# A change to a kernel

A Trainium2 kernel in raw Bass. Each change is traced through the code before it is run; then its result is given, and at the end why.

## The inputs

From the reference program:

~~~python
D_MODEL = 1024
BATCH = 1
SEQ = 128
DEPTH = 2
DEC_BATCH = 1
DEC_SEQ = 512
PAST_LEN = 128
GRID_W = 64
POOL_WINDOWS = (2, 4, 8, 16)
POOL_GROUP = 128
POOL_WIDTH = POOL_GROUP * len(POOL_WINDOWS)
N_HEADS = 8
QK_NOPE = 64
QK_ROPE = 32
QK_HEAD = QK_NOPE + QK_ROPE
V_HEAD = 64
Q_RANK = 384
KV_RANK = 256
ATTN_WIDTH = N_HEADS * V_HEAD
MIX_WIDTH = POOL_WIDTH + ATTN_WIDTH
IN_WIDTH = POOL_WIDTH + Q_RANK + KV_RANK + QK_ROPE
N_EXPERTS = 16
N_GROUPS = 4
EXPERTS_PER_GROUP = N_EXPERTS // N_GROUPS
TOP_K = 2
D_EXPERT = 256
ROPE_BASE = 10000.0
EPS = 1e-6
Q_BLOCK = 128
kernel_name = 'hybrid_pool_mla_moe_diffusion_step'
_drawn_inputs = setup_inputs
def setup_inputs(seed: int = 0) -> dict:
    key = jax.random.key(seed)
    ks = jax.random.split(key, 32)
    def nrm(k, shape, s):
        return jax.random.normal(k, shape, jnp.float32) * s
    def gain(k, shape):
        return 1.0 + 0.05 * jax.random.normal(k, shape, jnp.float32)
    return {
        'x_prompt': nrm(ks[0], (BATCH, SEQ, D_MODEL), 1.0),
        'x_sample': nrm(ks[1], (DEC_BATCH, DEC_SEQ, D_MODEL), 1.0),
        'cache_ckv': nrm(ks[2], (DEC_BATCH, DEPTH, PAST_LEN, KV_RANK), 1.0),
        'cache_krope': nrm(ks[3], (DEC_BATCH, DEPTH, PAST_LEN, QK_ROPE), 1.0),
        'c': nrm(ks[4], (DEC_BATCH, D_MODEL), 1.0),
        'c_ctx': nrm(ks[5], (D_MODEL,), 1.0),
        'ada_w': nrm(ks[6], (DEPTH, D_MODEL, 6 * D_MODEL), 0.5 * D_MODEL ** -0.5),
        'ada_b': nrm(ks[7], (DEPTH, 6 * D_MODEL), 0.02),
        'norm1_g': gain(ks[8], (DEPTH, D_MODEL)),
        'norm2_g': gain(ks[9], (DEPTH, D_MODEL)),
        'w_in': nrm(ks[10], (DEPTH, D_MODEL, IN_WIDTH), D_MODEL ** -0.5),
        'pool_w': nrm(ks[11], (DEPTH, len(POOL_WINDOWS), POOL_GROUP, POOL_GROUP), POOL_GROUP ** -0.5),
        'pool_scale': gain(ks[12], (DEPTH, POOL_WIDTH)),
        'q_a_norm_g': gain(ks[13], (DEPTH, Q_RANK)),
        'w_uq': nrm(ks[14], (DEPTH, Q_RANK, N_HEADS * QK_HEAD), Q_RANK ** -0.5),
        'kv_a_norm_g': gain(ks[15], (DEPTH, KV_RANK)),
        'w_ukv': nrm(ks[16], (DEPTH, KV_RANK, N_HEADS * (QK_NOPE + V_HEAD)), KV_RANK ** -0.5),
        'q_norm_g': gain(ks[17], (DEPTH, QK_HEAD)),
        'k_norm_g': gain(ks[18], (DEPTH, QK_HEAD)),
        'w_out': nrm(ks[19], (DEPTH, MIX_WIDTH, D_MODEL), MIX_WIDTH ** -0.5),
        'router_w': nrm(ks[20], (D_MODEL, N_EXPERTS), D_MODEL ** -0.5),
        'router_b': nrm(ks[21], (N_EXPERTS,), 0.01),
        'w_gate': nrm(ks[22], (DEPTH, N_EXPERTS, D_MODEL, D_EXPERT), D_MODEL ** -0.5),
        'w_up': nrm(ks[23], (DEPTH, N_EXPERTS, D_MODEL, D_EXPERT), D_MODEL ** -0.5),
        'w_down': nrm(ks[24], (DEPTH, N_EXPERTS, D_EXPERT, D_MODEL), D_EXPERT ** -0.5),
    }
def setup_inputs(seed=0):
    import zlib
    import numpy as np
    out = dict(_drawn_inputs(seed))
    spreads = {}
    factors = {'cache_ckv': 2.916,
     'cache_krope': 5.507,
     'q_a_norm_g': 6.488,
     'q_norm_g': 8.0,
     'k_norm_g': 8.0}
    for name, (base, spread) in spreads.items():
        noise = np.random.default_rng([zlib.crc32(name.encode()), seed]).standard_normal(out[name].shape)
        drawn = base * np.exp(spread * noise) if base else spread * noise
        out[name] = jnp.asarray(drawn.astype(out[name].dtype))
    for name, factor in factors.items():
        out[name] = (out[name] * factor).astype(out[name].dtype)
    return out
~~~

## The kernel

This version passes the check below. Parts that the changes do not touch are left out, as marked.

~~~python
from contextlib import ExitStack
import numpy as np
import concourse.bass as bass
from concourse import mybir
F32 = mybir.dt.float32
F16 = mybir.dt.float16
I32 = mybir.dt.int32
U32 = mybir.dt.uint32
ALU = mybir.AluOpType
ACT = mybir.ActivationFunctionType
AX = mybir.AxisListType
P = 128
DEPTH = 2
D = 1024
DC = D // P
SEQ, DEC = 128, 512
NT = (SEQ + DEC) // P
NTOK = NT * P
GRID_W = 64
# ... lines 20 to 23 left out
NOPE, ROPE, VH = 64, 32, 64
QH = NOPE + ROPE
QR, KVR = 384, 256
QC, KC = QR // P, KVR // P
INW = POOLW + QR + KVR + ROPE
NE, EG, GE = 16, 4, 4
# ... lines 30 to 37 left out
HALF = 512
CH = 32
NSTEP = 19
TILES = [(c_ * CH, CH) for c_ in range(P // CH)]
QUEUE = [0, 1, 1, 2]
FIRST_CHUNKS = P // CH
NSTEP_MIN = 2 * NTOK // P
NCHUNK = FIRST_CHUNKS * NSTEP
NQ = 3
# ... lines 47 to 54 stand in the diff
USED_0 = 4
EARLY = [[0, 1], list(range(NT))]
# ... lines 57 to 63 left out
PW = GAP + SEQ + GAP + DEC + GAP
CTX0, LAT0 = GAP, GAP + SEQ + GAP
# ... lines 66 to 82 left out
def constants():
    cols, at = [], {}
    def put(name, a):
        full = np.zeros((P, a.shape[1]), np.float32)
        full[:a.shape[0]] = a
        at[name] = (sum(c.shape[1] for c in cols), a.shape[1])
        cols.append(full)
# ... lines 90 to 101 left out
    row = np.repeat(np.arange(rows), GRID_W).astype(np.float32)
# ... lines 103 to 113 left out
    put("edge", np.tile(edge.reshape(1, -1), (P, 1)))
    i = np.arange(P)
    def half(name, a):
        full = np.zeros((P, a.shape[1] + a.shape[1] % 2), np.float16)
        full[:, :a.shape[1]] = a
        put(name, full.view(np.float32))
    half("upto", i[:, None] <= i[None, :])
    half("ones16", np.ones((P, P)))
    half("row", np.tile(i[None, :] + 1, (P, 1)))
    half("step", np.tile(np.arange(NSTEP)[None], (P, 1)))
    half("token", np.arange(NT)[None] * P + i[:, None])
    put("ones", np.ones((P, P), np.float32))
    put("lower", np.tile((i[:4, None] > i[None, :4]).astype(np.float32).reshape(1, -1), (P, 1)))
    half("chunk", np.tile(np.arange(NCHUNK)[None], (P, 1)))
# ... lines 128 to 137 stand in the diff
                pool_scale, q_a_norm_g, w_uq, kv_a_norm_g, w_ukv, q_norm_g, k_norm_g, w_out, router_w, router_b,
                w_gate, w_up, w_down, consts, y_prompt, y_sample, new_ckv, new_krope, const_at):
    es = ExitStack()
    with es:
        def sb(name, shape, dt=F32):
            return es.enter_context(nc.sbuf_tensor(name, shape, dt))
        def sem(name):
            return es.enter_context(nc.semaphore(name))
        x = sb("x", [P, NT, D])
        actT = sb("actT", [P, DC, NTOK])
        big = sb("big", [P, 39552])
# ... lines 149 to 160 left out
        mask16 = sb("mask16", [P, NT, NE], F16)
# ... lines 162 to 182 left out
        fin_s = sb("fin", [P, NE + 1], I32)
        def k_(name):
            a, n = const_at[name]
            return cst[:, a:a + n]
        def k16(name):
            return k_(name).bitcast(F16)
        ident = k_("ident")
        def view(t, lo, shape):
            n = int(np.prod(shape))
            v = t[:, lo:lo + n]
            if len(shape) == 2:
                return v.rearrange("p (a b) -> p a b", b=shape[1])
            if len(shape) == 3:
                return v.rearrange("p (a b c) -> p a b c", b=shape[1], c=shape[2])
            return v
        def at(lo, *shape):
            return view(big, lo, shape)
# ... lines 200 to 245 left out
        gate = at(37504, 2, D)
# ... lines 247 to 253 left out
        fin, n_more_s = fin_s[:, 0:NE], fin_s[:, NE:NE + 1]
        def slot_of(e):
            return PLACES[e % RING]
# ... lines 257 to 260 left out
        def landed(l, e):
            return 16 * (NE * l + e + 1)
        rt = 28672
# ... lines 264 to 277 left out
        least = view(big, rt + 160, (NE, NTOK // CH))
        nb = view(big, rt + 1670, (NE,))
# ... lines 280 to 296 left out
        idx = big[:, 35600:35600 + NSTEP].bitcast(U32)
        eland = big[:, 35620:35620 + NQ * NSTEP].bitcast(I32)
        eslot = big[:, 35700:35700 + NQ * NSTEP].bitcast(I32)
        is_ctx = big[:, 35780:35780 + NSTEP]
        is_ctx1 = big[:, 35800:35801]
        slot_0 = big[:, rt + 2710:rt + 2713].bitcast(F16)[:, 0:NT]
        slot_p = big[:, rt + 2690:rt + 2695].bitcast(F16)
        slot_q = big[:, rt + 2700:rt + 2705].bitcast(F16)
        onep = big[:, rt + 2840:rt + 3480].bitcast(F16).rearrange("p (j n) -> p j n", n=P)
        oneb = big[:, rt + 3480:rt + 3480 + 2 * NT * NSTEP // 2].bitcast(F16).rearrange("p (j n) -> p j n", n=NSTEP)
        part_l = [view(big, rt + 3700 + P * i, (P,)) for i in range(2)]
        slot_a = big[:, rt + 3610:rt + 3620].bitcast(U32)
# ... lines 309 to 323 stand in the diff
        slot_e = big[:, 37396:37396 + 2 * NT].bitcast(U32)
        lim = big[:, 37406:37407]
# ... lines 326 to 329 left out
        def early_rows_of(l, t, w):
# ... lines 331 to 333 left out
            if l == 0:
                return at(0, D) if i == 1 else at(22016 + (i - 2) * D, D)
# ... lines 336 to 344 left out
        pair = [es.enter_context(nc.psum_tensor(f"pair{i}", [P, 2 * HALF], F32)) for i in range(2)]
# ... lines 346 to 355 left out
        pos_f = a7[:, 320:320 + (NT_FIRST + 1) * NE].rearrange("p (t e) -> p t e", e=NE)
        pos_all = o6[:, 384:384 + (NT + 1) * NE].rearrange("p (t e) -> p t e", e=NE)
        rows_f, rows_g = pair[1][:, HALF:HALF + 1], pair[1][:, HALF + 1:HALF + 2]
        rows_list = a7[:, 400:400 + NSTEP]
# ... lines 360 to 365 left out
        mod_rows = nc.dram_tensor("mod_rows", [len(GROUPS), 2, 2 * D], F32, kind="Internal").ap()
# ... lines 367 to 374 left out
        ld_gate, ld_sg = sem("ld_gate"), sem("ld_sg")
        ada_used, ada_mm, ada_ev, ada_col, ada_cs = (sem(n) for n in ("ada_used", "ada_mm", "ada_ev", "ada_col", "ada_cs"))
        mod_st = sem("mod_st")
        ld_wg, ld_wu, ld_wd = sem("ld_wg"), sem("ld_wu"), sem("ld_wd")
# ... lines 379 to 389 left out
        dv, pl = sem("dve_chain"), sem("pool_chain")
# ... lines 391 to 393 left out
        r_one = lsem("r_one", 4)
        r_pe1, r_idx = lsem("r_pe1", 3), lsem("r_idx", 3)
# ... lines 396 to 413 left out
        op_mm, op_g, op_x = (lsem(n, 2 * NT) for n in ("op_mm", "op_g", "op_x"))
# ... lines 415 to 420 left out
        moe_in = [sem(f"g_in_{l}") for l in range(DEPTH)]
# ... lines 422 to 429 left out
        def _(sp):
# ... lines 431 to 443 left out
            def load_layer(l, expert_done):
# ... lines 445 to 462 left out
                if l > 0:
                    used, b_st = by_layer[l - 1][9:11]
                    n_more = sp.value_load(n_more_s[0:1, 0:1], min_val=NSTEP_MIN - 1, max_val=NSTEP - 1)
                    steps = sp.value_load(fin[0:1, 12:13], min_val=1, max_val=NSTEP)
                    sp.wait_ge(b_st, n_more * 16)
# ... lines 468 to 493 left out
            sp.dma_start(rb[:, :], router_b.rearrange("(a e) -> a e", a=1).broadcast_to([P, NE])).then_inc(ld_route, 16)
            rest = y_rows[NSTEP_MIN * P:, :].rearrange("(t p) (a n) -> p t a n", p=P, n=P)
            sp.wait_ge(ld_cond, 16 * 4)
            for t in range(NSTEP - NSTEP_MIN):
                sp.dma_start(rest[:, t], ident.unsqueeze(1).broadcast_to([P, DC, P])).then_inc(y_fill, 16)
            for l in range(DEPTH):
# ... lines 500 to 510 left out
                def spread(dst, gi, lo, count):
                    for c2 in range(2):
                        row = mod_rows[gi, c2, lo:lo + D].rearrange("(a n) -> a n", a=1)
                        sp.dma_start(dst[:, c2, :], row.broadcast_to([P, D])).then_inc(count, 16)
# ... lines 515 to 545 left out
                sp.dma_start(vw.gain, norm2_g[l].rearrange("(a n) -> a n", a=1).broadcast_to([P, D])).then_inc(ld_sg, 16)
                b_t, b_ta, b_td, b_sil, b_act, b_at, b_atc, b_sel, b_yd, used, b_st, b_end, *w_s = by_layer[l]
                def load_gate(e):
# ... lines 549 to 551 left out
                    if e > 0:
                        sp.wait_ge(ld_wg, landed(l, e - 1))
                    sp.dma_start(wg[slot_of(e)], w_gate[l, e].rearrange("(p k) n -> p (k n)", k=DC)).then_inc(ld_wg, 16)
                    return steps if e >= RING else None
                def load_up(e, steps):
                    if e >= RING:
                        sp.wait_ge(used, used_in(steps, 3))
                    if e > 0:
                        sp.wait_ge(ld_wu, landed(l, e - 1))
                    sp.dma_start(wu[slot_of(e)], w_up[l, e].rearrange("(p k) n -> p (k n)", k=DC)).then_inc(ld_wu, 16)
                def load_down(e, steps):
                    if e >= RING:
                        sp.wait_ge(used, used_in(steps, 5))
                    if e > 0:
                        sp.wait_ge(ld_wd, landed(l, e - 1))
                    sp.dma_start(wd[slot_of(e)][:, :, :], w_down[l, e].rearrange("(k p) n -> p k n", p=P)).then_inc(ld_wd, 16)
# ... lines 568 to 571 left out
                def expert_done(e):
                    steps = sp.value_load(fin[0:1, e:e + 1], min_val=1, max_val=NSTEP)
# ... lines 574 to 579 stand in the diff
                load_expert(1)
# ... lines 581 to 590 stand in the diff
                load_down(2, None)
# ... lines 592 to 597 stand in the diff
                load_down(4, None)
                sp.wait_ge(r_fin, L(r_fin) + 1)
# ... lines 600 to 604 left out
            for t in range(NT):
# ... lines 606 to 609 left out
                else:
# ... lines 611 to 613 left out
                    sp.dma_start(dst[:, HALF:D], x[:, t, HALF:D]).then_inc(out_done, 16)
            sp.wait_ge(out_done, (DEPTH + NT + 1) * 16)
        @block.tensor
        def _(pe):
# ... lines 618 to 623 left out
            def ada_step(gi, k):
# ... lines 625 to 644 left out
                if k == DC - 1:
                    pe.wait_ge(ada_used, gi * DC + DC)
                    pe.sem_inc(ada_mm, 1)
# ... lines 648 to 655 left out
            def early_rows(l):
                pe.wait_ge(e_tc, early_of(l + 1))
                for t in EARLY[l]:
                    if t == 4:
                        pe.wait_ge(c_x, passed(c_x, l) + 1)
                    for n in range(2):
                        dst, cols = early_bank(t)[n], slice(n * HALF, (n + 1) * HALF)
# ... lines 663 to 676 left out
            for l in range(DEPTH):
# ... lines 678 to 708 left out
                def in_part(t, part):
# ... lines 710 to 716 left out
                    if t == 0:
                        pe.wait_ge(ld_win[part], (l + 1) * 16)
                    lo, n, to = ((0, QR, 0), (QR, KVR + ROPE, HALF))[part]
# ... lines 720 to 724 left out
                def pool_in(n, part):
# ... lines 726 to 731 left out
                    to, t0, cols = ((0, P, DEC), (HALF, 0, P))[part]
# ... lines 733 to 959 left out
                def first_rows():
                    pe.wait_ge(r_one, L(r_one) + 1)
                    pe.wait_ge(op_g, L(op_g) + 2 * NT - 2)
# ... lines 963 to 974 left out
                for j in range(2 * NT):
# ... lines 976 to 978 left out
                    if j >= 4:
                        pe.wait_ge(op_g, L(op_g) + j - 3)
# ... lines 981 to 1005 left out
                pe.wait_ge(op_g, L(op_g) + 2 * NT - 2)
# ... lines 1007 to 1010 left out
                def all_places():
                    pe.wait_ge(r_mask, L(r_mask) + 2)
                    mm(pos_all[:, 0:NT, :], k16("upto"), mask16[:, :, :], start=True, stop=False, skip_group_check=True)
                    for i in range(NT):
                        after = NT - i
                        m = mm(pos_all[:, i + 1:i + 1 + after, :], k16("ones16"),
                               mask16[:, i, :].unsqueeze(1).broadcast_to([P, after, NE]), start=False, stop=(i == NT - 1),
                               skip_group_check=True)
                    m.then_inc(r_tot, 1)
                def second_rows():
                    pe.wait_ge(r_one, L(r_one) + 2)
# ... lines 1022 to 1024 left out
                def list_rows():
                    for j in range(2 * NT):
                        if j % NT == 0:
                            pe.wait_ge(r_one, L(r_one) + j // NT + 3)
# ... lines 1029 to 1036 left out
                def load_place(n):
                    land = pe.value_load(eland[0:1, bass.ds(n, 1)], min_val=16, max_val=landed(DEPTH - 1, NE - 1))
                    place = pe.value_load(eslot[0:1, bass.ds(n, 1)], min_val=0, max_val=RING - 1)
                    return land, bass.ds(place, 1)
                def weights_of(n, i, land, place):
                    if i % 2 == 0:
                        pe.wait_ge((ld_wg, ld_wu, ld_wd)[i // 2], land)
                    for w in w_s:
                        pe.wait_ge(w, n * NPIECES + i)
                    def weights(c, lo, cols):
                        if QUEUE[c] == 0:
# ... lines 1048 to 1060 stand in the diff
                    m.then_inc(used, 1)
                def down(n, k, weights):
                    pe.wait_ge(b_atc, n * 2 + (k + 1))
                    for j in range(2):
                        for c, (lo, m_) in enumerate(TILES):
                            m = mm(pair[1][lo:lo + m_, j * HALF:(j + 1) * HALF], acT[:, k, lo:lo + m_],
                                   weights(c, j * HALF, HALF), start=(k == 0), stop=(k == 1), tile_position=(0, lo),
                                   skip_group_check=True)
                    m.then_inc(used, 1)
# ... lines 1070 to 1077 left out
                def rest(n, land, place, last):
# ... lines 1079 to 1087 left out
                    pe.wait_ge(b_yd, n + 1)
                    for k in range(2):
                        down(n, k, weights_of(n, 4 + k, land, place))
                def fixed_rest(n):
# ... lines 1092 to 1121 stand in the diff
                n_more = pe.value_load(n_more_s[0:1, 0:1], min_val=NSTEP_MIN - 1, max_val=NSTEP - 1)
                def step(n, last):
# ... lines 1124 to 1130 stand in the diff
                for t in EARLY[l]:
                    tr(pair[0][:, t * P:(t + 1) * P], hot_e[t], ident).then_inc(b_t, 1)
            early_rows(DEPTH - 1)
        @block.scalar
        def _(act):
# ... lines 1136 to 1151 left out
            for l in range(DEPTH):
                vw = lay[l]
                def evac_h(t):
                    i = TURN_AT[l]["h", t]
                    act.wait_ge(t_mm, L(t_mm) + i + 1)
                    cols, src = slice(t * P, (t + 1) * P), tb4[:, :].rearrange("p (k n) -> p k n", n=P)
# ... lines 1158 to 1162 left out
                def evac_low(j):
                    if j == 0:
                        act.sem_inc(t_a, 1)
# ... lines 1166 to 1182 left out
                def u_evac(n):
# ... lines 1184 to 1186 left out
                    f(vw.u[:, G_ORDER[n], LAT0:LAT0 + DEC], pair[0][:, 0:DEC], ACT.Copy).then_inc(in_act, 1)
# ... lines 1188 to 1345 left out
                def rows_copy(n):
                    act.wait_ge(b_t, n)
                    f(xgT[:, 0:4, :], pair[0][:, 0:HALF].rearrange("p (k n) -> p k n", n=P), ACT.Copy).then_inc(b_ta, 1)
                def rows_copies(n):
                    rows_copy(n)
                    f(xgT[:, 4:8, :], pair[0][:, HALF:2 * HALF].rearrange("p (k n) -> p k n", n=P), ACT.Copy).then_inc(b_td, 1)
                w_a = w_s[0]
                def part_place(n):
                    land = act.value_load(eland[0:1, bass.ds(n + NSTEP, 1)], min_val=16, max_val=landed(DEPTH - 1, NE - 1))
                    place = act.value_load(eslot[0:1, bass.ds(n + NSTEP, 1)], min_val=0, max_val=RING - 1)
                    return land, wring[:, bass.ds(place, 1), :].rearrange("p a n -> p (a n)")
                def part_copy_w(n, part, i):
# ... lines 1358 to 1364 stand in the diff
                    act.wait_ge(used, used_at(n, 1))
                    f(sil, tb4[:, 0:DE], ACT.Silu).then_inc(b_sil, 1)
# ... lines 1367 to 1370 left out
                def store_y(n):
                    act.wait_ge(b_yd, n + 2)
# ... lines 1373 to 1393 left out
                def last_rows(n):
# ... lines 1395 to 1400 left out
                    for t in EARLY[l]:
                        f(hotT[t], pair[0][:, t * P:(t + 1) * P], ACT.Copy).then_inc(e_tc, 1)
                    if l + 1 < DEPTH:
# ... lines 1404 to 1410 stand in the diff
                store_y(0)
# ... lines 1412 to 1423 stand in the diff
                step(n_more, part_place(n_more), True)
        @block.gpsimd
        def _(pool):
            tt, ts = nc.gpsimd.tensor_tensor, nc.gpsimd.tensor_scalar
            mhalf = k_("mhalf")
            L = lambda s: passed(s, l)
            chain = [0]
            for l in range(DEPTH):
                vw = lay[l]
                def link(ins):
                    ins.then_inc(pl, 1)
                    chain[0] += 1
                    pool.wait_ge(pl, chain[0])
# ... lines 1437 to 1471 left out
                def pool_group(g):
# ... lines 1473 to 1476 left out
                    for lv in range(1, g + 1):
                        r, lo = 1 << (lv - 1), 1 << lv
# ... lines 1479 to 1526 left out
                    link(ts(ss[:, j:j + 1], ss2[:, 2 * t:2 * t + 1], ss2[:, 2 * t + 1:2 * t + 2], EPS, ALU.add, ALU.add))
                    tt(rs[:, j:j + 1], ss[:, j:j + 1], mhalf[:, 0:1], ALU.pow).then_inc(x_rs, 1)
# ... lines 1529 to 1535 stand in the diff
                for t in range(NT - 1):
# ... lines 1537 to 1539 left out
                pool.wait_ge(r_idx, L(r_idx) + 1)
                nc.gpsimd.indirect_dma_start(
                    xg_first, None, h2_rows[0:NT_FIRST * P, :], bass.IndirectOffsetOnAxis(ap=idx[:, 0:1], axis=0))\
# ... lines 1543 to 1546 left out
                pool.wait_ge(r_idx, L(r_idx) + 2)
                gather(1)
                pool.wait_ge(r_idx, L(r_idx) + 3)
# ... lines 1550 to 1559 left out
                before = pool.value_load(n_more_s[0:1, 0:1], min_val=NSTEP_MIN - 1, max_val=NSTEP - 1)
# ... lines 1561 to 1564 left out
                def reached(s, value):
                    pool.wait_ge(s, value)
                    pool.sem_inc(pl, 1)
                    chain[0] += 1
                    pool.wait_ge(pl, chain[0])
                reached(b_t, n_steps)
# ... lines 1571 to 1577 stand in the diff
                    for w in range(2):
                        rows(early_rows_of(l, t, w), slot_e, t, w)
# ... lines 1580 to 1586 left out
        def _(ve):
# ... lines 1588 to 1593 left out
            def link(ins):
                ins.then_inc(dv, 1)
                chain[0] += 1
                ve.wait_ge(dv, chain[0])
# ... lines 1598 to 1608 left out
            def add_last(l, t):
                for n in range(2):
                    cols = slice(n * HALF, (n + 1) * HALF)
# ... lines 1612 to 1643 left out
            for l in range(DEPTH):
# ... lines 1645 to 1651 left out
                def norm2(t):
                    ve.wait_ge(x_rs, L(x_rs) + NT + t + 1)
                    if t >= 2:
# ... lines 1655 to 1670 stand in the diff
                    return v.tensor_tensor(xn[0][:, cols], x[:, NT - 1, cols], vw.G[:, 1, cols], ALU.mult)
                def evac_h(t):
                    ve.wait_ge(t_mm, L(t_mm) + TURN_AT[l]["h", t] + 1)
                    cols, src = slice(t * P, (t + 1) * P), tb5[:, :].rearrange("p (k n) -> p k n", n=P)
                    c2 = ctx_of(t)
                    for k in range(4):
                        m = v.tensor_scalar(actT[:, 4 + k, cols], src[:, k, :], gcol[:, 4 + k, c2:c2 + 1],
# ... lines 1678 to 1687 left out
                def low_norm(t):
# ... lines 1689 to 1695 left out
                    stt = v.scalar_tensor_tensor
# ... lines 1697 to 1703 left out
                def u_evac(n):
# ... lines 1705 to 1707 left out
                    v.tensor_copy(vw.u[:, G_ORDER[n], CTX0:CTX0 + SEQ], pair[0][:, HALF:HALF + SEQ]).then_inc(in_dve, 1)
# ... lines 1709 to 1745 left out
                def k_norm(j):
# ... lines 1747 to 1762 left out
                    v.tensor_tensor(kn[:, :, 0:NOPE], kn[:, :, 0:NOPE],
                                    gk[:, 0:NOPE].unsqueeze(1).broadcast_to([P, H, NOPE]), ALU.mult).then_inc(k_n, 1)
# ... lines 1765 to 1860 left out
                def columns2_out(i):
# ... lines 1862 to 1873 left out
                    if i == 1:
                        ve.wait_ge(col2_ev, L(col2_ev) + 2)
                        ve.wait_ge(ld_route, 32)
                        v.tensor_tensor(rwg[:, :, :, :], rw[:, :, :].unsqueeze(2).broadcast_to([P, DC, 2, NE]),
                                        g2col[:, :, :].unsqueeze(3).broadcast_to([P, DC, 2, NE]), ALU.mult).then_inc(rwg_s, 1)
# ... lines 1879 to 1903 left out
                        else:
                            columns_out(3)
# ... lines 1906 to 1912 stand in the diff
                ve.wait_ge(off_mm, L(off_mm) + 1)
                v.tensor_tensor(off2[:, :, :], a7[0:2, 0:NE].unsqueeze(1).broadcast_to([2, 2, NE]),
                                ident[0:2, 0:2].unsqueeze(2).broadcast_to([2, 2, NE]), ALU.mult).then_inc(off_s, 1)
                tt, ts, red, stt = v.tensor_tensor, v.tensor_scalar, v.tensor_reduce, v.scalar_tensor_tensor
                def scale_logits(t):
                    ve.wait_ge(r_mm, L(r_mm) + t + 1)
                    ve.wait_ge(x_rs, L(x_rs) + NT + t + 1)
                    return stt(lgt[:, t, :], logits(t), rs[:, NT + t:NT + t + 1], off[:, ctx_of(t), :], ALU.mult, ALU.add)
                def ranks(out, val, cmp, n):
                    q = val.shape[1]
                    a = val.unsqueeze(3).broadcast_to([P, q, n, n])
# ... lines 1924 to 1947 left out
                def activation(n):
                    ve.wait_ge(b_sil, n + 1)
                    ve.wait_ge(used, used_at(n, 3))
                    for k in range(2):
                        cols = slice(k * P, (k + 1) * P)
                        v.tensor_tensor(act_n[:, cols], sil[:, cols], tb5[:, cols], ALU.mult).then_inc(b_act, 1)
                def gate_rows(n):
                    v.tensor_copy(is_ctx1, is_ctx[:, bass.ds(n, 1)]).then_inc(b_sel, 1)
                    ve.wait_ge(b_sel, n * 2 + 1)
                    stt(yb, gate[:, 0, :], is_ctx1, gate[:, 1, :], ALU.mult, ALU.add).then_inc(b_sel, 1)
                def scaled(n):
                    ve.wait_ge(used, used_at(n, 5))
                    ve.wait_ge(b_sel, n * 2 + 2)
                    tt(yb, pair[1][:, :], yb, ALU.mult).then_inc(b_yd, 1)
                for j in range(2 * NT):
# ... lines 1963 to 1971 left out
                    src = pair[t % 2][:, n * HALF:(n + 1) * HALF]
                    v.tensor_tensor(vw.out_s[j % 2], src, gate[:, ctx_of(t), n * HALF:(n + 1) * HALF], ALU.mult)\
                        .then_inc(op_g, 1)
                    ve.wait_ge(op_g, L(op_g) + j + 1)
                    xs = x[:, t, n * HALF:(n + 1) * HALF]
                    tt(xs, xs, vw.out_s[j % 2], ALU.add).then_inc(op_x, 1)
# ... lines 1978 to 1984 stand in the diff
                        ve.wait_ge(off_s, L(off_s) + 2)
                        scale_logits(0)
# ... lines 1987 to 1991 left out
                    if j == 8:
# ... lines 1993 to 1995 left out
                        v.tensor_copy(idx[:, 0:1], rows_f).then_inc(r_idx, 1)
# ... lines 1997 to 2002 left out
                stt(xn[0], xn[0], rs[:, 2 * NT - 1:2 * NT], vw.S[:, 1, :], ALU.mult, ALU.add)\
# ... lines 2004 to 2006 left out
                b_t, b_ta, b_td, b_sil, b_act, b_at, b_atc, b_sel, b_yd, used, b_st, b_end, *w_s = by_layer[l]
                ve.wait_ge(ld_gate, 64 * l + 64)
                link(tt(gate[:, 0, :], gate[:, 0, :], gate[:, 1, :], ALU.subtract))
                ve.wait_ge(r_tot, L(r_tot) + 2)
                link(v.tensor_copy(places, pos_all))
                pos, tot = places[:, 0:NT, :], places[:, NT, :]
                pos_x = places[:, 0:NT, 0:NFIX]
# ... lines 2014 to 2037 stand in the diff
                link(ts(start_m, startx, 0.0, None, ALU.add))
                tt(slot1, by_expert(base), pos, ALU.add)
                link(ts(start_m, start_m, FIRST_CHUNKS - 1, None, ALU.bitwise_and))
                ts(at_one, start_m[:, 0:NE], 1.0, None, ALU.is_equal)
                ts(at_two, start_m, 2.0, None, ALU.is_equal)
                ts(head, single[:, 0:NE], float(CH), float(CH), ALU.mult, ALU.add)
                link(ts(shift, single[:, 0:NE], float(CH), -2.0 * CH, ALU.mult, ALU.add))
                ts(tail, at_two[:, 1:NE + 1], -4096.0, 4096.0 - 2 * CH, ALU.mult, ALU.add)
                tt(shift, shift, at_two[:, 0:NE], ALU.mult)
                link(stt(shift2, single[:, 1:NE + 1], float(CH), at_one, ALU.mult, ALU.mult))
                stt(tail, nb, float(CH), tail, ALU.mult, ALU.add)
# ... lines 2049 to 2069 left out
                for w in range(2):
                    ws = slice(w * NT, (w + 1) * NT)
                    tt(oneb[:, ws, :], oneb[:, ws, :], bc(k16("token")[:, 0:NT], NSTEP), ALU.mult)
                    tt(onep[:, ws, :], k16("row").unsqueeze(1).broadcast_to([P, NT, P]), bc(slot_p[:, ws], P), ALU.is_equal)\
                        .then_inc(r_one, 1)
                ends = startx[:, 1:NE + 1]
                def rows_copy(n):
                    ve.wait_ge(b_t, n)
                    v.tensor_copy(xgT[:, 4:8, :], pair[0][:, HALF:2 * HALF].rearrange("p (k n) -> p k n", n=P)).then_inc(b_td, 1)
                ve.wait_ge(h_st[1], L(h_st[1]) + 16 * 2)
                gate_rows(0)
# ... lines 2081 to 2088 stand in the diff
                e0, e1, e2, e3 = (ecnt.rearrange("p (n j) -> p n j", j=FIRST_CHUNKS)[:, :, j] for j in range(4))
                link(ts(fin, fin, 2, None, ALU.logical_shift_right))
                ts(n_more_s, fin[:, NE - 1:NE], -1.0, None, ALU.add).then_inc(r_fin, 1)
                activation(1)
                tt(cut0, e1, e0, ALU.is_gt)
                tt(cut1, e2, e1, ALU.is_gt)
                tt(to_a, e2, e1, ALU.subtract)
                tt(to_b0, e2, e0, ALU.subtract)
                link(tt(to_b3, e1, e3, ALU.subtract))
                tt(both, cut0, cut1, ALU.mult)
                link(tt(cut1, cut1, cut0, ALU.is_gt))
# ... lines 2100 to 2103 left out
                tt(tile_e[:, 1, :], e1, to_a, ALU.add)
                link(tt(tile_e[:, 2, :], e3, to_b3, ALU.add))
# ... lines 2106 to 2112 stand in the diff
                link(stt(at_4, tile_es, 4.0, tile_es, ALU.is_equal, ALU.subtract))
                link(tt(at_3, at_3, at_4, ALU.add))
# ... lines 2115 to 2117 left out
                w_d = w_s[1]
                def part_place(n):
                    land = ve.value_load(eland[0:1, bass.ds(n + 2 * NSTEP, 1)], min_val=16,
                                         max_val=landed(DEPTH - 1, NE - 1))
                    place = ve.value_load(eslot[0:1, bass.ds(n + 2 * NSTEP, 1)], min_val=0, max_val=RING - 1)
                    return land, wring[:, bass.ds(place, 1), :].rearrange("p a n -> p (a n)")
                def part_copy_w(n, part, i):
# ... lines 2125 to 2131 stand in the diff
                    link(tt(gts, sig.rearrange("p (t g) k -> p t (g k)", g=EG), mask16[:, :, :], ALU.mult))
                    link(red(den, gts, AX.X, ALU.add))
                    link(v.reciprocal(den, den))
                    link(tt(gts, gts, bc(den, NE), ALU.mult))
                    for w in range(2):
                        m = tt(hot[:, w], slot1, bc(pick[:, w, :], NE), ALU.is_equal)
# ... lines 2138 to 2144 left out
                def early_gates():
# ... lines 2146 to 2148 left out
                    stt(gates_e, rel, 1.0, gates2[:, :], ALU.is_lt, ALU.mult).then_inc(e_idx, 1)
                def early_hot(t):
                    ts(hot_e[t], k16("row"), rel[:, t:t + 1], gates2[:, t:t + 1], ALU.is_equal, ALU.mult)
                    link(ts(hot_b[t], k16("row"), rel[:, NT + t:NT + t + 1], gates2[:, NT + t:NT + t + 1], ALU.is_equal, ALU.mult))
# ... lines 2153 to 2155 left out
                def step(n, part, last):
                    part_copy_w(n, part, 3)
                    part_copy_w(n, part, 4)
                    if not last:
# ... lines 2160 to 2166 stand in the diff
                        part_copy_w(n + 1, following, 0)
                    ve.wait_ge(b_st, n * 16)
# ... lines 2169 to 2172 left out
                    if not last:
                        part_copy_w(n + 1, following, 1)
                    if last:
                        ve.wait_ge(used, used_at(n, 5))
                        ve.wait_ge(b_sel, n * 2 + 2)
                        for h in range(2):
                            cols = slice(h * HALF, (h + 1) * HALF)
                            tt(yb[:, cols], pair[1][:, cols], yb[:, cols], ALU.mult).then_inc(e_y, 1)
# ... lines 2181 to 2200 stand in the diff
                step(n_more, part_place(n_more), True)
            l = DEPTH - 1
# ... lines 2203 to 2213 left out
    table, at = constants()
# ... lines 2215 to 2227 left out
~~~

## The check

Each version is built for the chip and then run in the instruction-level simulator with its race detector on. The run must end, and the outputs must be finite and agree with the reference within bounds. A version can fail by a data race, a semaphore race, a deadlock, NaN or inf, wrong values, a read of memory that it has not written, or a refusal by the build. The simulator fills memory that was never written with NaN and refuses most reads of bytes that still belong to an earlier tile. The race detector takes semaphore waits and drains, with what follows from them, as order. Queue order serves between TensorE's matmuls and transposes, except in the row-tile case below; on another engine it does not order a compute instruction's write after an earlier compute instruction's read, whatever the distance. It also counts as data races, when nothing orders them, two engines on one PSUM bank and 32-partition quadrant, reads included; two matmuls from different row tiles of one tiling mode into one bank and quadrant; and two Pool instructions in which different Q7 cores both read or both write the same 16 partitions, the cores being counted from each operand's start partition. A wait on an engine's compute instruction covers its earlier compute instructions. Most reads of SBUF or PSUM bytes last written under another tensor's name are refused, padding included.

## Change 1, to the kernel above

~~~diff
--- before.py
+++ after.py
@@ -47,8 +47,9 @@
 NSLOT = NSTEP * P
 RING = 5
 PLACES = (1, 2, 3, 0, 4)
-FIXED = 2
-NFIX = 4
+FIXED = ((0, 0, 1, 1), (0, 1, 2, 2))
+NFIXED = len(FIXED)
+NFIX = 3
 NT_FIRST = 3
 PIECE = D
 NPIECES = 6
@@ -128,10 +129,9 @@
     least = np.tile((np.arange(NTOK // CH) * CH).astype(np.float32), (NE, 1))
     least[1:NFIX, 1] = 0
     least[NFIX:, 0] = -1
-    least[NFIX + 1::2, 1] = -1
-    least[NFIX, 0:3] = -1
+    least[NFIX::2, 1] = -1
     half("least", np.tile(least.reshape(1, -1), (P, 1)))
-    put("fix", np.tile(np.arange(NFIX, dtype=np.float32)[None] * CH, (P, 1)))
+    put("fix", np.tile(np.float32([[0, 64, 64, 128, 96, 128, 64, 64, 0, 32, 32, 64]]), (P, 1)))
     put("mhalf", np.full((P, 8), -0.5, np.float32))
     return np.concatenate(cols, 1), at
 def step_kernel(nc, x_prompt, x_sample, cache_ckv, cache_krope, c, c_ctx, ada_w, ada_b, norm1_g, norm2_g, w_in, pool_w,
@@ -309,15 +309,16 @@
         slot_b = big[:, rt + 3620:rt + 3630].bitcast(U32)
         prod = view(part_s, 0, (2, NT, NE))
         fix_u, fix_v = view(big, rt + 2060, (NFIX,)), view(big, rt + 2064, (NFIX,))
+        fix_0, fix_w, fix_top, fix_m = (k_("fix")[:, NFIX * i:NFIX * (i + 1)] for i in range(4))
         fix_c, tot_c = view(big, rt + 2070, (NE,)), view(big, rt + 2090, (NE,))
         base = view(big, rt + 2110, (NE,))
-        beyond, fix_s, fix_n, fix_h = (view(big, rt + 2130 + 20 * i, (NT, NFIX)) for i in range(4))
+        beyond, fix_s, fix_n, fix_h = (view(big, rt + 2130 + 16 * i, (NT, NFIX)) for i in range(4))
         places = view(big, rt + 2210, (NT + 1, NE))
-        slot_f = big[:, rt + 2716:rt + 2722].bitcast(F16).rearrange("p (t e) -> p t e", e=NFIX)
-        slot_g = big[:, rt + 2724:rt + 2734].bitcast(F16).rearrange("p (t e) -> p t e", e=NFIX)
+        slot_f = big[:, rt + 2716:rt + 2719].bitcast(F16).rearrange("p (t e) -> p t e", e=2)
+        slot_g = big[:, rt + 2724:rt + 2734].bitcast(F16).rearrange("p (e t) -> p t e", t=NT)[:, :, 0:NFIX]
         ones_flat = big[:, rt + 2840:rt + 3480].bitcast(F16)
-        onep_f = ones_flat[:, 0:NT_FIRST * P].rearrange("p (t e n) -> p t e n", e=NFIX, n=CH)
-        onep_g = ones_flat[:, NT_FIRST * P:(NT_FIRST + NT) * P].rearrange("p (t e n) -> p t e n", e=NFIX, n=CH)
+        onep_f = ones_flat[:, 0:NT_FIRST * P].rearrange("p (t e n) -> p t e n", e=2, n=2 * CH)
+        onep_g = ones_flat[:, NT_FIRST * P:(NT_FIRST + NT) * P].rearrange("p (t n) -> p t n", n=P)
         list_f = [ones_flat[:, t * P:(t + 1) * P] for t in range(NT_FIRST)]
         list_g = [ones_flat[:, (NT_FIRST + t) * P:(NT_FIRST + t + 1) * P] for t in range(NT)]
         rel, gates_e = big[:, 37376:37376 + 2 * NT], big[:, 37386:37386 + 2 * NT]
@@ -574,6 +575,7 @@
                     sp.wait_ge(used, used_in(steps, 5))
                 load_expert(0)
                 sp.wait_ge(s_pv, L(s_pv) + 1 + NGRP)
+                sp.wait_ge(ld_sg, 80 * l + 48)
                 spread(vw.S, 3 * l + 1, D, ld_sg)
                 sp.wait_ge(pool_d, L(pool_d) + NG)
                 sp.wait_ge(pool_mm, L(pool_mm) + NG)
@@ -581,10 +583,10 @@
                 sp.wait_ge(op_mm, L(op_mm) + 2 * NT - 1)
                 load_gate(2)
                 load_up(2, None)
+                sp.wait_ge(op_g, L(op_g) + 2 * NT)
+                spread(gate, 3 * l + 2, D, ld_gate)
                 sp.wait_ge(op_x, L(op_x) + 2 * NT)
                 load_gate(3)
-                sp.wait_ge(op_g, L(op_g) + 2 * NT)
-                spread(gate, 3 * l + 2, D, ld_gate)
                 sp.wait_ge(h_gain, L(h_gain) + 1)
                 load_up(3, None)
                 sp.wait_ge(r_pt, L(r_pt) + NT)
@@ -592,6 +594,7 @@
                 sp.wait_ge(h_ready, L(h_ready) + 2 * NT)
                 load_down(3, None)
                 sp.wait_ge(op_mm, L(op_mm) + 2 * NT)
+                sp.wait_ge(moe_in[l], 32)
                 load_gate(4)
                 load_up(4, None)
                 sp.wait_ge(r_slot, L(r_slot) + 1)
@@ -1048,13 +1051,15 @@
                             return wring[:, place, i * PIECE + lo:i * PIECE + lo + cols].rearrange("p a n -> p (a n)")
                         return parts[QUEUE[c]][i % 3][:, lo:lo + cols]
                     return weights
-                def fixed_weights(i):
+                def fixed_weights(n, i):
                     if i % 2 == 0:
-                        pe.wait_ge((ld_wg, ld_wu, ld_wd)[i // 2], landed(l, NFIX - 1))
-                    return lambda c, lo, cols: at(6144 * slot_of(c) + i * PIECE + lo, cols)
-                def gate_up(i, weights):
+                        pe.wait_ge((ld_wg, ld_wu, ld_wd)[i // 2], landed(l, max(FIXED[n])))
+                    return lambda c, lo, cols: at(6144 * slot_of(FIXED[n][c]) + i * PIECE + lo, cols)
+                def gate_up(i, weights, between=None):
                     dst = (tb4, tb5)[i // 2]
                     for k in range(4 * (i % 2), 4 * (i % 2) + 4):
+                        if between and k % 4 == 2:
+                            between()
                         for c, (lo, m_) in enumerate(TILES):
                             m = mm(dst[lo:lo + m_, 0:DE], xgT[:, k, lo:lo + m_], weights(c, k % 4 * DE, DE),
                                    start=(k == 0), stop=(k == DC - 1), tile_position=(0, lo), skip_group_check=True)
@@ -1092,30 +1097,29 @@
                     turn_act(n, 0)
                     turn_act(n, 1)
                     pe.wait_ge(b_yd, n + 1)
-                    down(n, 0, fixed_weights(4))
+                    down(n, 0, fixed_weights(n, 4))
                     pe.wait_ge(g_in, n * 16 + 32)
                     turn_rows(range(DC)).then_inc(b_t, 1)
-                    down(n, 1, fixed_weights(5))
+                    down(n, 1, fixed_weights(n, 5))
                 pe.sem_inc(used, USED_0)
                 pe.wait_ge(op_g, L(op_g) + 2 * NT)
                 pe.wait_ge(g_in, 16)
                 turn_rows(range(DC), xg_first).then_inc(b_t, 1)
                 pe.wait_ge(b_ta, 1)
                 pe.wait_ge(b_td, 1)
-                gate_up(0, fixed_weights(0))
-                gate_up(1, fixed_weights(1))
-                all_places()
-                gate_up(2, fixed_weights(2))
+                gate_up(0, fixed_weights(0, 0))
+                gate_up(1, fixed_weights(0, 1), all_places)
+                gate_up(2, fixed_weights(0, 2))
                 second_rows()
-                gate_up(3, fixed_weights(3))
+                gate_up(3, fixed_weights(0, 3))
                 fixed_rest(0)
                 pe.wait_ge(b_ta, 2)
                 pe.wait_ge(b_td, 2)
-                gate_up(0, fixed_weights(0))
-                gate_up(1, fixed_weights(1))
+                gate_up(0, fixed_weights(1, 0))
+                gate_up(1, fixed_weights(1, 1))
                 list_rows()
-                gate_up(2, fixed_weights(2))
-                gate_up(3, fixed_weights(3))
+                gate_up(2, fixed_weights(1, 2))
+                gate_up(3, fixed_weights(1, 3))
                 fixed_rest(1)
                 pe.wait_ge(r_slot, L(r_slot) + 1)
                 pe.wait_ge(r_fin, L(r_fin) + 1)
@@ -1124,7 +1128,7 @@
                     land, place = load_place(n)
                     products(n, land, place)
                     rest(n, land, place, last)
-                with pe.Fori(FIXED, n_more) as i:
+                with pe.Fori(NFIXED, n_more) as i:
                     step(i, False)
                 step(n_more, True)
                 pe.wait_ge(e_hot, l + 1)
@@ -1358,7 +1362,7 @@
                     land, slot = part
                     if i % 2 == 0:
                         act.wait_ge((ld_wg, ld_wu, ld_wd)[i // 2], land)
-                    if n is not FIXED or i > 2:
+                    if n is not NFIXED or i > 2:
                         act.wait_ge(used, used_at(n, i - 3))
                     f(parts[1][i % 3], slot[:, i * PIECE:(i + 1) * PIECE], ACT.Copy).then_inc(w_a, 1)
                 def activation(n):
@@ -1404,7 +1408,7 @@
                         act.wait_ge(e_y, 2 * l + 2)
                         act.dma_start(y_rows[bass.ds(n * P, P), :], yb).then_inc(b_end, 16)
                 act.wait_ge(op_mm, L(op_mm) + 2 * NT)
-                act.sem_inc(w_a, FIXED * NPIECES - 1)
+                act.sem_inc(w_a, NFIXED * NPIECES - 1)
                 rows_copies(1)
                 act.wait_ge(y_fill, 16 * (NSTEP - NSTEP_MIN))
                 fixed_step(0)
@@ -1412,12 +1416,12 @@
                 fixed_step(1)
                 act.wait_ge(r_fin, L(r_fin) + 1)
                 act.wait_ge(r_slot, L(r_slot) + 1)
-                part = part_place(FIXED)
+                part = part_place(NFIXED)
                 for i in range(3):
-                    part_copy_w(FIXED, part, i)
+                    part_copy_w(NFIXED, part, i)
                 store_y(1)
                 n_more = act.value_load(n_more_s[0:1, 0:1], min_val=NSTEP_MIN - 1, max_val=NSTEP - 1)
-                for n in range(FIXED, NSTEP_MIN - 2):
+                for n in range(NFIXED, NSTEP_MIN - 2):
                     part = step(n, part, False)
                 with act.Fori(NSTEP_MIN - 2, n_more) as i:
                     step(i, part_place(i), False)
@@ -1529,7 +1533,7 @@
                 g_in = moe_in[l]
                 b_t = by_layer[l][0]
                 def gather(b):
-                    if b >= FIXED:
+                    if b >= NFIXED:
                         pool.wait_ge(b_t, b)
                     nc.gpsimd.indirect_dma_start(
                         xg, None, h2_rows, bass.IndirectOffsetOnAxis(ap=idx[:, b:b + 1], axis=0)).then_inc(g_in, 16)
@@ -1571,7 +1575,7 @@
                 reached(b_st, before * 16)
                 reached(used, used_in(before, 5))
                 if l == 0:
-                    steps_13 = pool.value_load(fin[0:1, 13:14], min_val=FIXED, max_val=NSTEP)
+                    steps_13 = pool.value_load(fin[0:1, 13:14], min_val=NFIXED, max_val=NSTEP)
                     reached(used, used_in(steps_13, 5))
                 pool.wait_ge(e_idx, l + 1)
                 for t in EARLY[l]:
@@ -1655,16 +1659,18 @@
                         ve.wait_ge(h_st[t % 2], L(h_st[t % 2]) + 16 * (t // 2))
                     c2 = ctx_of(t)
                     h2 = xn[t % 2]
+                    if t == 0:
+                        ve.wait_ge(ld_sg, 80 * (l + 1))
                     link(v.scalar_tensor_tensor(h2, x[:, t, :], rs[:, NT + t:NT + t + 1], vw.G[:, c2, :], ALU.mult, ALU.mult))
                     if t == NT - 2:
                         first_slots()
                     v.tensor_tensor(h2, h2, vw.S[:, c2, :], ALU.add).then_inc(h_ready, 1)
                 def first_slots():
                     ve.wait_ge(r_tot, L(r_tot) + 1)
-                    v.tensor_scalar(fix_u, pos_f[:, NT_FIRST, 0:NFIX], float(CH), None, ALU.min)
-                    link(v.tensor_tensor(slot_f, pos_f[:, 0:NT_FIRST, 0:NFIX], mask16[:, 0:NT_FIRST, 0:NFIX], ALU.mult))
-                    in_row = k16("row")[:, 0:CH].unsqueeze(1).unsqueeze(1).broadcast_to([P, NT_FIRST, NFIX, CH])
-                    v.tensor_tensor(onep_f, in_row, slot_f.unsqueeze(3).broadcast_to([P, NT_FIRST, NFIX, CH]), ALU.is_equal)\
+                    v.tensor_tensor(fix_u, pos_f[:, NT_FIRST, 0:NFIX], fix_top, ALU.min)
+                    link(v.tensor_tensor(slot_f, pos_f[:, 0:NT_FIRST, 0:2], mask16[:, 0:NT_FIRST, 0:2], ALU.mult))
+                    in_row = k16("row")[:, 0:2 * CH].unsqueeze(1).unsqueeze(1).broadcast_to([P, NT_FIRST, 2, 2 * CH])
+                    v.tensor_tensor(onep_f, in_row, slot_f.unsqueeze(3).broadcast_to([P, NT_FIRST, 2, 2 * CH]), ALU.is_equal)\
                         .then_inc(r_one, 1)
                 def gain_half(n):
                     cols = slice(n * HALF, (n + 1) * HALF)
@@ -1906,7 +1912,7 @@
                 for g in range(1, NG):
                     pool_evac(g)
                 ve.wait_ge(ld_gate, 64 * l + 32)
-                ve.wait_ge(ld_sg, 80 * (l + 1))
+                ve.wait_ge(ld_sg, 80 * l + 48)
                 for c2 in range(2):
                     v.scalar_tensor_tensor(vw.G[:, c2, :], vw.G[:, c2, :], 1.0, vw.gain, ALU.add, ALU.mult).then_inc(dv, 1)
                     chain[0] += 1
@@ -1978,7 +1984,7 @@
                     if j == 0:
                         ve.wait_ge(off_mm, L(off_mm) + 2)
                         v.tensor_copy(off[:, :, :], a7[:, 2 * NE:4 * NE].rearrange("p (a b) -> p a b", b=NE)).then_inc(off_s, 1)
-                        v.memset(startx[:, 0:1], float(FIXED * FIRST_CHUNKS))
+                        v.memset(startx[:, 0:1], float(NFIXED * FIRST_CHUNKS))
                         v.memset(fix_c, 0.0)
                         v.memset(single[:, 0:1], 0.0)
                     if j == 6:
@@ -2014,24 +2020,28 @@
                 each_tile = lambda q: q.unsqueeze(1).broadcast_to([P, NT, NFIX])
                 link(tt(beyond, pos_x, each_tile(fix_u), ALU.subtract))
                 link(tt(slot_g, beyond, mask16[:, :, 0:NFIX], ALU.mult))
-                tt(onep_g, k16("row")[:, 0:CH].unsqueeze(1).unsqueeze(1).broadcast_to([P, NT, NFIX, CH]),
-                   slot_g.unsqueeze(3).broadcast_to([P, NT, NFIX, CH]), ALU.is_equal).then_inc(r_one, 1)
-                ts(fix_v, fix_u, -1.0, float(P), ALU.mult, ALU.add)
-                link(ts(fix_c[:, 0:NFIX], fix_u, float(CH), None, ALU.add))
+                tt(onep_g[:, :, 2 * CH:], k16("row")[:, 0:2 * CH].unsqueeze(1).broadcast_to([P, NT, 2 * CH]),
+                   slot_g[:, :, 2:3].broadcast_to([P, NT, 2 * CH]), ALU.is_equal)
+                tt(onep_g[:, :, 0:2 * CH].rearrange("p t (e n) -> p t e n", n=CH),
+                   k16("row")[:, 0:CH].unsqueeze(1).unsqueeze(1).broadcast_to([P, NT, 2, CH]),
+                   slot_g[:, :, 0:2].unsqueeze(3).broadcast_to([P, NT, 2, CH]), ALU.is_equal).then_inc(r_one, 1)
+                tt(fix_v, fix_w, fix_u, ALU.subtract)
+                link(tt(fix_c[:, 0:NFIX], fix_u, fix_m, ALU.add))
                 link(tt(tot_c, tot, fix_c, ALU.subtract))
                 link(tt(least, bc(tot_c, NTOK // CH), k16("least").rearrange("p (e k) -> p e k", k=NTOK // CH), ALU.is_gt))
                 link(red(nb, least, AX.X, ALU.add))
                 ve.wait_ge(r_pe1, L(r_pe1) + 2)
                 v.tensor_copy(idx[:, 1:2], rows_g).then_inc(r_idx, 1)
-                ts(is_ctx[:, 0:FIXED], pair[1][:, HALF:HALF + FIXED], float(SEQ), None, ALU.is_lt).then_inc(b_yd, 1)
-                link(v.tensor_tensor_scan(startx[:, 1:NE + 1], k_("ones")[:, 0:NE], nb, float(FIXED * FIRST_CHUNKS),
+                ts(is_ctx[:, 0:NFIXED], pair[1][:, HALF:HALF + NFIXED], float(SEQ), None, ALU.is_lt).then_inc(b_yd, 1)
+                link(v.tensor_tensor_scan(startx[:, 1:NE + 1], k_("ones")[:, 0:NE], nb, float(NFIXED * FIRST_CHUNKS),
                                           ALU.mult, ALU.add))
-                tt(fix_s, pos_x, each_tile(k_("fix")), ALU.add)
+                tt(fix_s, pos_x, each_tile(fix_0), ALU.add)
                 link(stt(fix_h, beyond, 0.0, each_tile(fix_v), ALU.is_gt, ALU.mult))
+                tt(fix_n, pos_x, each_tile(fix_c[:, 0:NFIX]), ALU.is_gt)
                 link(tt(fix_s, fix_s, fix_h, ALU.add))
-                stt(fix_s, beyond, float(CH), fix_s, ALU.is_le, ALU.mult)
-                ts(fix_n, beyond, float(CH), None, ALU.is_gt)
+                link(tt(beyond, pos_x, each_tile(fix_c[:, 0:NFIX]), ALU.is_le))
                 activation(0)
+                link(tt(fix_s, fix_s, beyond, ALU.mult))
                 by_expert = lambda q: q.unsqueeze(1).broadcast_to([P, NT, NE])
                 stt(base, startx[:, 0:NE], float(CH), fix_c, ALU.mult, ALU.subtract)
                 ts(single[:, 1:NE + 1], nb, 1.0, None, ALU.is_equal)
@@ -2081,8 +2091,8 @@
                 scaled(0)
                 link(tt(ecmp, ends.unsqueeze(1).broadcast_to([P, NCHUNK, NE]), bc(k16("chunk"), NE), ALU.is_le))
                 ve.wait_ge(r_pe1, L(r_pe1) + 3)
-                v.tensor_copy(idx[:, FIXED:NSTEP], rows_list[:, FIXED:NSTEP]).then_inc(r_idx, 1)
-                ts(is_ctx[:, FIXED:NSTEP], rows_list[:, FIXED:NSTEP], float(SEQ), None, ALU.is_lt)
+                v.tensor_copy(idx[:, NFIXED:NSTEP], rows_list[:, NFIXED:NSTEP]).then_inc(r_idx, 1)
+                ts(is_ctx[:, NFIXED:NSTEP], rows_list[:, NFIXED:NSTEP], float(SEQ), None, ALU.is_lt)
                 link(red(ecnt, ecmp, AX.X, ALU.add))
                 ts(fin, ends, float(FIRST_CHUNKS - 1), None, ALU.add)
                 link(ts(ecnt, ecnt, float(NE - 1), None, ALU.min))
@@ -2106,7 +2116,7 @@
                 tile_es = tile_e.rearrange("p a b -> p (a b)")
                 ts(eland, tile_es, 16.0, float(landed(l, 0)), ALU.mult, ALU.add)
                 link(ts(eslot, tile_es, 13.0, None, ALU.mult))
-                ve.sem_inc(w_s[1], FIXED * NPIECES - 1)
+                ve.sem_inc(w_s[1], NFIXED * NPIECES - 1)
                 link(ts(eslot, eslot, 6, None, ALU.logical_shift_right))
                 link(stt(tile_es, eslot, -float(RING), tile_es, ALU.mult, ALU.add))
                 ts(at_3, tile_es, 3.0, 4.0, ALU.is_equal, ALU.mult)
@@ -2125,7 +2135,7 @@
                     land, slot = part
                     if i % 2 == 0:
                         ve.wait_ge((ld_wg, ld_wu, ld_wd)[i // 2], land)
-                    if n is not FIXED or i > 2:
+                    if n is not NFIXED or i > 2:
                         ve.wait_ge(used, used_at(n, i - 3))
                     v.tensor_copy(parts[2][i % 3], slot[:, i * PIECE:(i + 1) * PIECE]).then_inc(w_d, 1)
                 def token_gates():
@@ -2160,7 +2170,7 @@
                         following = part_place(n + 1)
                     part_copy_w(n, part, 5)
                     activation(n)
-                    if n is FIXED:
+                    if n is NFIXED:
                         token_gates()
                     if not last:
                         rows_copy(n + 2)
@@ -2181,20 +2191,20 @@
                         return
                     scaled(n)
                     part_copy_w(n + 1, following, 2)
-                    if n is FIXED:
+                    if n is NFIXED:
                         early_gates()
                     if isinstance(n, int) and n - 3 in EARLY[l]:
                         early_hot(n - 3)
                     return following
-                part = part_place(FIXED)
-                part_copy_w(FIXED, part, 0)
+                part = part_place(NFIXED)
+                part_copy_w(NFIXED, part, 0)
                 ve.wait_ge(b_st, 16)
                 gate_rows(1)
-                part_copy_w(FIXED, part, 1)
+                part_copy_w(NFIXED, part, 1)
                 scaled(1)
-                part_copy_w(FIXED, part, 2)
+                part_copy_w(NFIXED, part, 2)
                 n_more = ve.value_load(n_more_s[0:1, 0:1], min_val=NSTEP_MIN - 1, max_val=NSTEP - 1)
-                for n in range(FIXED, NSTEP_MIN - 2):
+                for n in range(NFIXED, NSTEP_MIN - 2):
                     part = step(n, part, False)
                 with ve.Fori(NSTEP_MIN - 2, n_more) as i:
                     step(i, part_place(i), False)
~~~

### Trace

1. The hunks in order.
   - Constants: `FIXED` becomes expert tuples (0,0,1,1) and (0,1,2,2), `NFIXED`=2, `NFIX` 4→3.
   - `least` floors change. `fix` grows from 4 to 12 fp32 columns.
   - Views: `fix_0/w/top/m`, `beyond..fix_h` at stride 16, `slot_f`, `slot_g`, `onep_f`, `onep_g`.
   - SP: a new `ld_sg` wait before the S spread, the gate spread ahead of the `op_x` wait, and a `moe_in[l]` ≥ 32 wait before `load_gate(4)`.
   - PE: `fixed_weights(n, i)`, and `all_places` run inside `gate_up(1)`.
   - ACT and Pool: renames.
   - DVE: `ld_sg` wait split in two, `first_slots` rewritten, second-slot arithmetic rewritten, renames.

2. Slot arithmetic. The constants are fix_0=[0,64,64], fix_w=[128,96,128], top=[64,64,0], m=[32,32,64]. With u=min(first total, top), a row with pos ≤ u gets fix_0+pos, so expert 0 fills 1..64 and expert 1 fills 65..128 of tile 0. Beyond u, the slot is fix_0+pos+w−u. For b=pos−u this gives 128+b, 160+b and 192+b. Those are tile 1's chunk 0, chunk 1 and chunks 2–3, matching (0,1,2,2). The caps `fix_c`=u+m are 32, 32 and 64 rows beyond u. They agree.

3. One-hots. `onep_f` is 3·2·64=384 elements, equal to `NT_FIRST*P`. `onep_g` writes columns 64..127 from expert 2 against rows 1..64, and 0..63 as two 32-wide blocks for experts 0 and 1. All 128 columns of each list are written before `r_one` is incremented; that increment sits on the later DVE instruction, and a wait on it covers the earlier one. `slot_f` is 3 fp32 = 6 halves = 3·2. `slot_g` has 20 halves as (e=4, t=5), with 0:3 written and only 0:3 read. Values up to 640 are exact in fp16, and negatives or zeros match no row. `r_one` still rises four times per layer.

4. Do the four views overlap? Each holds 5·3=15 words at stride 16 from rt+2130, ending at rt+2193, below `places` at rt+2210. `fix_u` ends at rt+2062, `fix_v` starts at rt+2064. They are disjoint.

5. Is the reuse of `beyond` ordered? `slot_g` and `fix_h`, its readers, are both linked. The `is_le` result is then linked and read by the linked multiply after `activation(0)`. `fix_c` was linked before `fix_n` and `is_le`. `fix_n` precedes further links, so later readers are covered. Its meaning, pos > u+m, agrees with `base` subtracting `fix_c`. The DVE operands there are in SBUF; `fix_u` takes one PSUM and one SBUF input, which the Trainium skill's PSUM page permits (at most one tensor input from PSUM).

6. Chunk floors. Queue 1 serves two chunks, so no tile may hold four distinct experts. That needs two consecutive inner experts with one chunk each. Experts 1 and 2 have zero or at least two; 3,5,..,15 at least two; 4,6,..,14 at least one. Two inner singles never adjoin. The minimum sequence from chunk 8 is 3,3,4,5 | 5,6,7,7 | 8,9,9,10 and so on; the old one was 4,4,4,5 | 5,6,7,7. The least sum is 7·2+6=20, same as 3+12+5. With 40 chunks of rows the last tile index stays at least 9, meeting `NSTEP_MIN - 1`. At most about 64 chunks arise, 16 tiles, under 19.

7. Tile 2 = (3,3,4,5): cut0=0, cut1=1. The ACT part keeps `e1`=3, and the difference `to_b0`=`e2`−`e0`=1 takes PE's chunk to 4, with DVE on 5; the selecting lines are left out. Could DVE's copy of expert 5 deadlock? `load_gate(5)` needs expert 0's last step, fin=(8+3)>>2=2, hence step 1's gate pieces. DVE copies only after `activation(1)`, by which time those are done. In the ring, experts e and e+5 have at least 6 chunks between them, so they never share a tile. Closed.

8. Weight waits. Step 0 waits for `landed(l, 1)`, step 1 for `landed(l, 2)`. Loads are serial per semaphore (`landed(l, e - 1)` before load e), so each threshold means all that data landed. Expert 3 is no longer awaited by the fixed steps; its later readers wait on their own `land`, and reuse of its slot waits on `used` plus the preceding landings. Chunk mapping `slot_of(FIXED[n][c])` gives slots 1,1,2,2 and then 1,2,3,3, matching step 2's rows.

9. SP's new wait on 32. Does gather(1) need anything SP issues afterwards? Gather(1) needs `r_idx`+2, from DVE after `r_pe1`+2, from PE `second_rows`. Before that PE needs wg and wu of expert 1, issued by `load_expert(1)`. DVE needs `ld_gate` 64l+64, from the gate spread, issued before this wait. `r_slot` and `load_down(4)` come later and are not needed. No cycle. Could a third gather help reach 32? Gather(2) waits for `b_t` ≥ 2, which PE raises after its own `g_in` ≥ 32. Only two DMAs can meet it.

10. `ld_sg`. The total per layer is 80 = five DMAs: G twice, gain, S twice. SP waits for 80l+48 before issuing S, so DVE's wait for 80l+48 cannot be met by S bytes. The Trainium skill's DMA page warns that two DMAs in flight sharing a semaphore can mix counts; this wait removes that case between the groups. The first printed reader of S, `norm2` at t=0, waits for 80(l+1); the NT−1 tile's use of S comes later on DVE. The G spread lines are left out, but the count of 48 fits them.

11. Gate spread earlier. It still waits for `op_g` 2·NT, which covers every out-projection read of `gate`. The `op_x` instruction reads `out_s` and x only, so the removed predecessor protected nothing in 37504..39552. `load_gate(3)` still follows `op_x`.

12. `all_places` runs at k=6 of `gate_up(1)`. Its `start=True` clears bits in `o6`'s bank only, while the open gate sums are in `tb4`. The PSUM page limits the clear to the written bank and quadrants, so those sums survive. All are full-height row tiles, leaving no row-tile clash. It waits for `r_mask`+2, before which DVE has no printed need of `used` from this step. `m` is local, and the piece's `used` increment still comes once, from `gate_up`.

13. Remaining items. `n is NFIXED` compares small ints 2, as before. The memset of `startx` gives 8. Constants grow 32 bytes per partition; the full sum cannot be formed.

14. Forecast: no fault follows from any printed line. The riskiest access is DVE's early G update on the split `ld_sg` count, closed by `sp.wait_ge(ld_sg, 80 * l + 48)` ahead of the S spread. The next is the new SP wait on `moe_in[l]`, closed by the independence of gather(1) from later loads. The version should pass.

Verdict before the run: it passes the check (chance of passing: 84 in 100).

### Result

The version passed the check. It also gave the right result on a Trainium2 chip.

## Why change 1 passed

A near version failed with a data race:

~~~text
RaceCondition: Single-core race (core 0)
READ(big) without proper synchronization with prior op WRITE(big) which is DVE instruction #438, but this READ is only synchronized with DVE instructions through #437.
Prior Instruction I-9813 : DVE TensorTensor wait:S[dve_chain]>=132 out=[dt.float32@big_set+30802:[[39552, 128], [1, 15]]] in=[dt.float32@big_set+30882:[[39552, 128], [16, 5], [1, 3]], dt.float32@big_set+30742:[[39552, 128], [0, 5], [1, 3]]] op=AluOpType.is_le 
[cut]
~~~

From that version to this one:

~~~diff
--- before.py
+++ after.py
@@ -2040,5 +2040,5 @@
                 tt(fix_n, pos_x, each_tile(fix_c[:, 0:NFIX]), ALU.is_gt)
                 link(tt(fix_s, fix_s, fix_h, ALU.add))
-                tt(beyond, pos_x, each_tile(fix_c[:, 0:NFIX]), ALU.is_le)
+                link(tt(beyond, pos_x, each_tile(fix_c[:, 0:NFIX]), ALU.is_le))
                 activation(0)
                 link(tt(fix_s, fix_s, beyond, ALU.mult))
~~~

The most fragile place is the second use of `beyond`. The change overwrites it with a mask, `link(tt(beyond, pos_x, each_tile(fix_c[:, 0:NFIX]), ALU.is_le))`, and reads it after `activation(0)` in `link(tt(fix_s, fix_s, beyond, ALU.mult))`. `link` increments `dv` on the write and makes DVE wait for the new count, so the read is ordered.

The near version lacks only that `link`. Its message blames a DVE write with `ALU.is_le` at 30802 = 28672 + 2130, the address of `beyond`, reading 30882 (`places`) and 30742 (`fix_c`). The read is synchronized only through DVE #437, and the write is #438. The reader is cut off, but is likely the following multiply. `activation(0)` between them does not help: its waits are on `b_sil` and `used`, and no printed line makes either follow the mask write.

The deciding rule is the check's, and the message shows it applied: a DVE read after a DVE write needs a semaphore wait or an explicit drain, and, as the Vector engine page says, the automatic DRAIN does not make it safe. Overwriting `beyond` is itself safe, because its last reader, the `fix_h` instruction, is linked first.

The passing version also gave the right result on the chip. The near version on a chip: not run.

The trace in hindsight. The forecast was right. Step 5 decided it: the mask "is then linked and read by the linked multiply". Step 14 ranked other accesses as riskiest.

Step 6, "At most about 64 chunks arise, 16 tiles": by row counts alone, 1280 rows over the six experts with floor one give up to 45 chunks; 14 more for the seven with floor two and 8 fixed make 67, or 68 where expert 1 takes two chunks for 33 rows, 17 tiles either way, still under 19.

Step 7, "experts e and e+5 have at least 6 chunks between them": experts 0 and 5 can have 3 (expert 3 two, expert 4 one), experts 1 and 6 five. Three still keep them out of one tile.

Step 7's queue choice and step 10's G spread rested on left-out lines. The pass settles both for the tested inputs.

To carry over. When a DVE change reuses a scratch view for a new value read a few instructions later, check that the write itself or a later DVE compute instruction carries an increment that DVE waits for before that read, or that an explicit drain stands between, and that the view's old readers were covered in the same way first; intervening DVE instructions that wait on other semaphores do not supply it unless what they wait for follows the write.
